# A change to a kernel

A Trainium2 kernel in Tile for eight cores. Each change is traced through the code before it is run; then its result is given, and at the end why.

## The inputs

From the reference program:

~~~python
D_MODEL = 4096
BATCH = 1
SEQ = 256
DEPTH = 1
MLA_HEADS = 16
Q_LORA_RANK = 1024
KV_LORA_RANK = 512
QK_NOPE_DIM = 128
QK_ROPE_DIM = 64
QK_HEAD_DIM = QK_NOPE_DIM + QK_ROPE_DIM
V_HEAD_DIM = 128
MLA_WIDTH = MLA_HEADS * V_HEAD_DIM
ROPE_THETA = 10000.0
Q_BLOCK = 128
DIL_GROUPS = ((128, 1), (512, 4), (2048, 16))
N_DIL_GROUPS = 3
DSWA_HEADS_PER_GROUP = 8
DSWA_HEADS = N_DIL_GROUPS * DSWA_HEADS_PER_GROUP
DSWA_HEAD_DIM = 128
DSWA_QKV_WIDTH = DSWA_HEADS * DSWA_HEAD_DIM
DSWA_WIDTH = DSWA_HEADS_PER_GROUP * DSWA_HEAD_DIM
REL_BUCKETS = 32
REL_MAX_DISTANCE = 1024
DEEPNORM_ALPHA = (2.0 * DEPTH) ** 0.25
DEEPNORM_BETA = (8.0 * DEPTH) ** -0.25
LN_EPS = 1e-5
RMS_EPS = 1e-6
NEG_INF = -1e30
IN_SPLITS = (
    Q_LORA_RANK,
    KV_LORA_RANK + QK_ROPE_DIM,
    DSWA_QKV_WIDTH,
    DSWA_QKV_WIDTH,
    DSWA_QKV_WIDTH,
    MLA_WIDTH,
    DSWA_WIDTH,
    D_MODEL,
    D_MODEL,
)
IN_WIDTH = sum(IN_SPLITS)
DSWA_V_START = IN_OFFSETS[3]
~~~

The reference program's inputs, by name, type and shape, before any split over the cores:

~~~text
x: bfloat16 [1, 256, 4096]
emb_ln_g: bfloat16 [4096]
emb_ln_b: bfloat16 [4096]
rel_bias: bfloat16 [32, 24]
w_in: bfloat16 [1, 4096, 22080]
q_a_norm_g: bfloat16 [1, 1024]
w_q_b: bfloat16 [1, 1024, 3072]
kv_a_norm_g: bfloat16 [1, 512]
w_kv_b: bfloat16 [1, 512, 4096]
w_o_mla: bfloat16 [1, 2048, 4096]
w_o_dswa: bfloat16 [1, 1024, 4096]
w_out: bfloat16 [1, 4096, 4096]
ln_g: bfloat16 [1, 4096]
ln_b: bfloat16 [1, 4096]
~~~

## The kernel

This version passes the check below.

~~~python
import math
import numpy as np
import ml_dtypes
from concourse import mybir, bass
BF = mybir.dt.bfloat16
F32 = mybir.dt.float32
ACT = mybir.ActivationFunctionType
ALU = mybir.AluOpType
AX = mybir.AxisListType
EN = mybir.EngineType
CORES = ("core_a", "core_b", "hbm")
GROUP = [list(range(8))]
ALPHA = 2.0 ** 0.25
S, D = 256, 4096
O_KV, O_DQ, O_DK, O_DV = 1024, 1600, 4672, 7744
O_GM, O_GD, O_RM, O_RD = 10816, 12864, 13888, 17984
def input_shard_spec():
    return {
        "x": (None, None, CORES),
        "emb_ln_g": (CORES,),
        "emb_ln_b": (CORES,),
        "w_q_b": (None, None, CORES),
        "w_kv_b": (None, None, CORES),
        "w_o_mla": (None, None, CORES),
        "w_o_dswa": (None, None, CORES),
        "w_out": (None, None, CORES),
        "rel_bias": (None, CORES),
        "ln_g": (None, CORES),
        "ln_b": (None, CORES),
    }
def _bias_select():
    rel = np.arange(-255, 256)
    n = np.abs(rel)
    nf = np.maximum(n, 1).astype(np.float32)
    large = 8 + (np.log(nf / np.float32(8)) / np.float32(math.log(1024 / 8)) * np.float32(8)).astype(np.int32)
    large = np.minimum(large, 15)
    bucket = np.where(rel > 0, 16, 0) + np.where(n < 8, n, large)
    m = np.zeros((35, 511), np.float32)
    m[bucket, np.arange(511)] = 1.0
    for g, (w, dil) in enumerate(((128, 1), (512, 4), (2048, 16))):
        half = w // (2 * dil)
        ok = (n % dil == 0) & (n // dil <= half)
        m[32 + g] = ~ok
    return m.astype(ml_dtypes.bfloat16)
def _group_select():
    m = np.zeros((3, 24), np.float32)
    for h in range(24):
        m[h // 8, h] = -1e30
    return m.astype(ml_dtypes.bfloat16)
def _rope_table():
    pos = np.arange(S, dtype=np.float32)
    inv = (1.0 / (np.float32(10000.0) ** (np.arange(0, 64, 2, dtype=np.float32) / np.float32(64)))).astype(np.float32)
    ang = (pos[:, None] * inv[None, :]).astype(np.float32)
    c, s = np.cos(ang).T, np.sin(ang).T
    cos = np.concatenate([c, c, c, c], 0)
    sin = np.concatenate([s, -s, s, -s], 0)
    return np.stack([cos, sin], 1).astype(np.float32)
def kernel(tc, ins, outs):
    nc = tc.nc
    pid = nc.partition_id()
    v, sc, te, gp, sy = nc.vector, nc.scalar, nc.tensor, nc.gpsimd, nc.sync
    out = outs[0][0]
    x = ins["x"][0]
    win = ins["w_in"][0]
    c_sel = nc.inline_tensor(_bias_select(), "bias_select")
    c_grp = nc.inline_tensor(_group_select(), "group_select")
    c_rope = nc.inline_tensor(_rope_table(), "rope_table")
    eye = np.eye(128, dtype=np.float32)
    c_id = nc.inline_tensor(np.concatenate([eye, eye[::-1]], 1).astype(ml_dtypes.bfloat16), "ident_flip")
    toe = nc.dram_tensor("toeplitz", [3, 511], BF)
    with tc.sbuf_pool(name="lay", bufs=1) as lay, \
            tc.sbuf_pool(name="one", bufs=1) as one, \
            tc.sbuf_pool(name="wp", bufs=7) as wp, \
            tc.sbuf_pool(name="tmp", bufs=2) as tmp, \
            tc.psum_pool(name="acc", bufs=4) as accp, \
            tc.psum_pool(name="att", bufs=2) as attp, \
            tc.psum_pool(name="tp", bufs=2) as tpp, \
            tc.manual_schedule(engines={EN.PE, EN.SP, EN.Activation, EN.DVE}):
        def T(shape, dt, name):
            return one.tile(shape, dt, name=name)
        def L(shape, dt, name, offset):
            return lay.tile(shape, dt, name=name, offset=offset)
        streams = iter(range(99))
        def gather(dst, src):
            with tc.collective(replica_groups=GROUP, shared_outs=[dst], sems=1, stream="s%d" % next(streams)) as cc:
                (r,) = cc.sems
                inc = cc.remote_dma_broadcast_einops(dst, src, remote_sem=r, repeat="R p f -> S p R f")
                cc.wait_inc(r, inc, acquire=[dst])
        def after(inst, other):
            tc.add_manual_dep(inst.ins, other.ins.name,
                              mybir.DependencyInfo(mybir.DependencyClass.Sync, mybir.DependencyReason.DATA),
                              reason="bandwidth")
        xo = L([128, 2, 512], BF, "xo", 66336)
        rows = T([8, 128], BF, "rows")
        rows2 = T([12, 128], BF, "rows2")
        ident_flip = T([128, 256], BF, "ident_flip")
        ident, flip = ident_flip[:, 0:128], ident_flip[:, 128:256]
        sy.dma_start(out=xo[:, 0, :], in_=x[0:128, :])
        sy.dma_start(out=xo[:, 1, :], in_=x[128:256, :])
        sc.dma_start(out=ident_flip[:], in_=c_id[:, :])
        sc.dma_start(out=rows[0:4, :], in_=ins["emb_ln_g"][:].rearrange("(a b) -> a b", b=128))
        sc.dma_start(out=rows[4:8, :], in_=ins["emb_ln_b"][:].rearrange("(a b) -> a b", b=128))
        wqk = L([128, 4, 1600], BF, "wqk", 0)
        def load_wqk(k, n, cols):
            return sy.dma_start(out=wqk[:, k:k + n, cols], in_=win[bass.ds(pid * 512 + k * 128, n * 128), cols]
                                .rearrange("(k p) n -> p k n", p=128))
        load_wqk(0, 1, slice(0, 768))
        load_wqk(1, 1, slice(0, 768))
        def load_w(src, off, width, ks, kc, gates=(), later=None):
            res = []
            for i, k in enumerate(range(0, ks, kc)):
                t = wp.tile([128, kc, width], BF, name="w", tag="w")
                cols = src[k * 128:(k + kc) * 128, :] if off is None else src[k * 128:(k + kc) * 128, bass.ds(off, width)]
                d = sy.dma_start(out=t[:], in_=cols.rearrange("(k p) n -> p k n", p=128))
                for at, g in gates:
                    if at == i:
                        after(d, g)
                if later and later[0] == i:
                    later[1].append(d)
                res.append(t)
            return lambda k: res[k // kc][:, k % kc, :]
        warm = T([128, 512], BF, "warm")
        v.memset(warm[:], 0.0)
        wact = T([128, 1], F32, "wact")
        sc.activation(wact[:], warm[:, 0:1], ACT.Exp)
        def warm_up(widths):
            a = accp.tile([128, 512], F32, name="a", tag="acc")
            for width in widths:
                te.matmul(a[:, 0:width], warm[:, 0:128], warm[:, 0:width], start=True, stop=True)
        warm_up([512] * 7 + [256])
        stp = T([128, 2, 6], F32, "stp")
        for t in range(2):
            bn = v.bn_stats(stp[:, t, :], xo[:, t, :])
        stev = T([128, 8, 2, 6], F32, "stev")
        gather(stev[:].rearrange("p r t f -> p r (t f)"), stp[:].rearrange("p t f -> p (t f)"))
        after(load_wqk(2, 2, slice(0, 768)), bn)
        load_wqk(0, 2, slice(768, 1600))
        load_wqk(2, 2, slice(768, 1600))
        nhalf = T([128, 2], F32, "nhalf")
        gp.memset(nhalf[:], -0.5)
        onesf = T([128, 128], F32, "onesf")
        gp.memset(onesf[:], 1.0)
        onesb = T([128, 1], BF, "onesb")
        gp.memset(onesb[:], 1.0)
        rs = L([128, 8, 442], F32, "rs", 12800)
        gp.memset(rs[:, :, 384:416], 0.0)
        gwb = T([128, 13, 2], F32, "gwb")
        gp.memset(gwb[:, 12, :], 0.0)
        gcol = T([128, 21], F32, "gcol")
        gp.memset(gcol[:, 20:21], 1.0)
        own = T([128, 2, S], BF, "own")
        gp.memset(own[:], 0.0)
        for t in range(2):
            gp.tensor_copy(own[:, t, t * 128:(t + 1) * 128], ident)
        identf = T([128, 128], F32, "identf")
        gp.tensor_copy(identf[:], ident)
        prow = tpp.tile([128, 8], BF, name="prow", tag="tp")
        te.transpose(prow[:], rows[:], ident[0:8, 0:8])
        v.tensor_copy(gcol[:, 0:8], prow[:])
        xg = L([128, 2, 4, 258], BF, "xg", 62208)
        pxs = []
        v.tensor_copy(xg[:, 0, :, 256], gcol[:, 0:4])
        v.tensor_copy(xg[:, 0, :, 257], gcol[:, 4:8])
        gp.memset(xg[:, 1, :, 256:258], 0.0)
        for i in range(2):
            px = tpp.tile([128, 2, S], BF, name="px", tag="tp")
            for k in range(2):
                for t in range(2):
                    te.transpose(px[:, k, t * 128:(t + 1) * 128], xo[:, t, (2 * i + k) * 128:(2 * i + k + 1) * 128], ident)
            for k in range(2):
                sc.activation(xg[:, 0, 2 * i + k, 0:256], px[:, k, :], ACT.Copy, scale=gcol[:, 2 * i + k:2 * i + k + 1])
            pxs.append(px)
        def xg_low(i):
            for k in range(2):
                g = v.scalar_tensor_tensor(xg[:, 1, 2 * i + k, 0:256], pxs[i][:, k, :], gcol[:, 2 * i + k:2 * i + k + 1],
                                           xg[:, 0, 2 * i + k, 0:256], op0=ALU.mult, op1=ALU.subtract)
            return g
        xg_ready = xg_low(0)
        def bias_rows():
            pv = tpp.tile([3, 511], F32, name="pv", tag="tp")
            te.matmul(pv[:], hsel[:], sel[:], start=True, stop=True)
            vb = T([3, 511], BF, "vb")
            sc.copy(vb[:], pv[:])
            sc.dma_start(out=toe[:, :], in_=vb[:])
            prow = tpp.tile([128, 12], BF, name="prow", tag="tp")
            te.transpose(prow[:], rows2[:], ident[0:12, 0:12])
            v.tensor_copy(gcol[:, 8:20], prow[:])
        dq_t = []
        def load_dq(i):
            dq_t.append(wp.tile([128, 8, 384], BF, name="w", tag="w"))
            return sy.dma_start(out=dq_t[-1][:], in_=win[i * 1024:(i + 1) * 1024, bass.ds(pid * 384 + O_DQ, 384)]
                                .rearrange("(k p) n -> p k n", p=128))
        def w_dq(k):
            return dq_t[k // 8][:, k % 8, :]
        after(load_dq(0), xg_ready)
        sel = T([35, 511], BF, "sel")
        sy.dma_start(out=sel[:], in_=c_sel[:, :])
        hsel = T([35, 3], BF, "hsel")
        sy.dma_start(out=hsel[0:32, :], in_=ins["rel_bias"][:, :])
        sy.dma_start(out=hsel[32:35, :], in_=c_grp[:, bass.ds(pid * 3, 3)])
        ropo = T([64, 2, 32], F32, "ropo")
        sy.dma_start(out=ropo[:], in_=c_rope[0:64, :, bass.ds(pid * 32, 32)])
        sy.dma_start(out=rows2[0:8, :], in_=ins["q_a_norm_g"][0].rearrange("(a b) -> a b", b=128))
        sy.dma_start(out=rows2[8:12, :], in_=ins["kv_a_norm_g"][0].rearrange("(a b) -> a b", b=128))
        def qa_tiles(ms, borrowed=0, hook=None):
            accs = {m: (attp.tile([128, 258], F32, name="a2", tag="s") if i < borrowed else
                        accp.tile([128, 258], F32, name="a", tag="acc")) for i, m in enumerate(ms)}
            for k in range(4):
                if k == 3 and hook:
                    hook()
                for hl in range(2):
                    for m in ms:
                        mw = 128 if m < 12 else 64
                        te.matmul(accs[m][0:mw, :], wqk[:, k, m * 128:m * 128 + mw], xg[:, hl, k, :],
                                  start=k == 0 and hl == 0, stop=k == 3 and hl == 1)
            return accs
        def qa_evict(accs):
            for m, a in accs.items():
                mw = 128 if m < 12 else 64
                src = a[0:mw, 0:256].rearrange("p (s t) -> p s t", s=8)
                if m % 2 == 0:
                    d = v.tensor_copy(rs[0:mw, :, m * 32:(m + 1) * 32], src)
                    v.tensor_copy(gwb[0:mw, m, :], a[0:mw, 256:258])
                else:
                    sc.copy(rs[0:mw, :, m * 32:(m + 1) * 32], src)
                    sc.copy(gwb[0:mw, m, :], a[0:mw, 256:258])
            return d
        mv = T([128, 2, 2], F32, "mv")
        stc = T([128, 2, 8, 6], F32, "stc")
        rstd = T([128, 2], F32, "rstd")
        nmr = T([128, 2], F32, "nmr")
        hown = T([128, 2, 512], F32, "hown")
        hto = L([128, 4, S], BF, "hto", 70432)
        v.tensor_copy(stc[:], stev[:].rearrange("p r t f -> p t r f"))
        for t in range(2):
            v.bn_aggr(mv[:, t, :], stc[:, t, :, :])
        v.tensor_scalar(rstd[:], mv[:, :, 1], 1e-5, None, op0=ALU.add)
        gp.tensor_tensor(rstd[:], rstd[:], nhalf[:], op=ALU.pow)
        xg_low(1)
        v.scalar_tensor_tensor(nmr[:], mv[:, :, 0], -1.0, rstd[:], op0=ALU.mult, op1=ALU.mult)
        sc.activation(hown[:, 0, :], xo[:, 0, :], ACT.Identity, bias=nmr[:, 0:1], scale=rstd[:, 0:1])
        v.tensor_scalar(hown[:, 1, :], xo[:, 1, :], mv[:, 1, 0:1], rstd[:, 1:2], op0=ALU.subtract, op1=ALU.mult)
        def h_transposed():
            for t in (1, 0):
                ph = tpp.tile([128, 4, 128], F32, name="ph", tag="tp")
                for k in range(4):
                    te.transpose(ph[:, k, :], hown[:, t, k * 128:(k + 1) * 128], identf[:])
                for k in range(4):
                    dst = hto[:, k, t * 128:(t + 1) * 128]
                    if t == 1:
                        sc.activation(dst, ph[:, k, :], ACT.Identity, bias=gcol[:, 4 + k:5 + k], scale=gcol[:, k:k + 1])
                    else:
                        evicted.append(v.tensor_scalar(dst, ph[:, k, :], gcol[:, k:k + 1], gcol[:, 4 + k:5 + k],
                                                       op0=ALU.mult, op1=ALU.add))
        evicted = []
        first = qa_tiles(range(6), borrowed=2, hook=h_transposed)
        hT = L([128, 32, S], BF, "hT", 29056)
        gather(hT[:].rearrange("p (r k) f -> p r (k f)", k=4), hto[:].rearrange("p k f -> p (k f)"))
        after(load_dq(1), evicted[-1])
        load_dq(2)
        load_dq(3)
        qa_evict({m: first[m] for m in (2, 3, 4, 5, 0, 1)})
        qa_evict(qa_tiles(range(6, 8)))
        bias_rows()
        dgs = T([128, 2, 2, 32], F32, "dgs")
        for t in range(2):
            for i, col in enumerate((mv[:, t, 0:1], rstd[:, t:t + 1])):
                v.tensor_scalar(dgs[:, t, i, :], own[:, t, bass.ds(pid * 32, 32)], col, None, op0=ALU.mult)
        qa_evict(qa_tiles(range(8, 10)))
        pmr = tpp.tile([128, 2, 32], F32, name="pmr", tag="tp")
        for t in range(2):
            te.matmul(pmr[:], onesf[:], dgs[:, t, :, :], start=t == 0, stop=t == 1)
        qa_evict(qa_tiles(range(10, 12)))
        qa_evict(qa_tiles([12]))
        whole = v.tensor_copy(rs[:, :, 416:442], gwb[:].rearrange("p m c -> p (m c)").unsqueeze(1).to_broadcast([128, 8, 26]))
        rcv = L([128, 8, 442], F32, "rcv", 72480)
        with tc.collective(replica_groups=GROUP, shared_outs=[rcv[:]], sems=1, stream="parts") as cc:
            (r,) = cc.sems
            inc = cc.remote_dma_broadcast_einops(rcv[:], rs[:], remote_sem=r, rearrange="R p S f -> S p R f")
            cc.wait_inc(r, inc, acquire=[rcv[:]])
        w_dk = load_w(win, pid * 384 + O_DK, 384, 32, 8, gates=((0, whole),))
        mr = T([128, 2, 32], F32, "mr")
        v.tensor_copy(mr[:], pmr[:])
        bias = T([128, 3, 2, S], BF, "bias")
        tap = toe[:, :]
        for t in range(2):
            src = bass.AP(tap.tensor, 128 - 128 * t, [[1, 128], [511, 3], [1, S]])
            sy.dma_start(out=bias[:, :, t, :], in_=src)
        late = []
        w_dv = load_w(win, pid * 384 + O_DV, 384, 32, 8, later=(3, late))
        wqb = T([128, 8, 384], BF, "wqb")
        sy.dma_start(out=wqb[:], in_=ins["w_q_b"][0].rearrange("(k p) n -> p k n", p=128))
        rope = T([128, 2, S], F32, "rope")
        sy.dma_start(out=rope[:], in_=c_rope[:, :, :])
        wkvb = T([128, 4, 512], BF, "wkvb")
        sy.dma_start(out=wkvb[:], in_=ins["w_kv_b"][0].rearrange("(k p) n -> p k n", p=128))
        w_gm = load_w(win, pid * 256 + O_GM, 256, 32, 16)
        w_gd = load_w(win, pid * 128 + O_GD, 128, 32, 32)
        w_r = [[load_w(win, pid * 512 + (off + 256 * c), 256, 32, 16) for off in (O_RM, O_RD)] for c in range(2)]
        gbo = T([128, 2, 512], BF, "gbo")
        lngb = T([128, 2, 512], BF, "lngb")
        for i, (one_gb, last_gb) in enumerate((("emb_ln_g", "ln_g"), ("emb_ln_b", "ln_b"))):
            sy.dma_start(out=gbo[:, i, :], in_=ins[one_gb][:].partition_broadcast(128))
            sy.dma_start(out=lngb[:, i, :], in_=ins[last_gb][0].partition_broadcast(128))
        wom = L([128, 16, 512], BF, "wom", 0)
        sy.dma_start(out=wom[:], in_=ins["w_o_mla"][0].rearrange("(k p) n -> p k n", p=128))
        def proj(w, cols, hooks={}):
            accs = [accp.tile([128, S], F32, name="a", tag="acc") for _ in cols]
            for c in range(4):
                for c0, a in zip(cols, accs):
                    for k in range(c * 8, c * 8 + 8):
                        te.matmul(a[:], w(k)[:, c0:c0 + 128], hT[:, k, :], start=k == 0, stop=k == 31)
                if c in hooks:
                    hooks[c]()
            return accs
        dqT = T([128, 3, S], BF, "dqT")
        dkT = T([128, 3, S], BF, "dkT")
        dvt = T([128, 2, 384], BF, "dvt")
        def tok(ap, n):
            return ap.unsqueeze(1).to_broadcast([128, n, 32])
        def feat(ap, n):
            return ap.unsqueeze(2).to_broadcast([128, n, 32])
        for j, a in enumerate(proj(w_dq, (0, 128, 256))):
            sc.activation(dqT[:, j, :], a[:], ACT.Copy, scale=128.0 ** -0.5)
        v.tensor_tensor(rcv[:, 0:4, :], rcv[:, 0:4, :], rcv[:, 4:8, :], op=ALU.add)
        v.tensor_tensor(rcv[:, 0:2, :], rcv[:, 0:2, :], rcv[:, 2:4, :], op=ALU.add)
        qk = T([128, 442], F32, "qk")
        v.tensor_tensor(qk[:], rcv[:, 0, :], rcv[:, 1, :], op=ALU.add)
        qk3 = qk[:, 0:416].rearrange("p (m t) -> p m t", t=32)
        gwr = qk[:, 416:442].rearrange("p (m c) -> p m c", c=2)
        u = T([128, 13, 32], F32, "u")
        v.tensor_tensor(u[:], tok(mr[:, 0, :], 13), feat(gwr[:, :, 0], 13), op=ALU.mult)
        v.tensor_tensor(u[:], qk3, u[:], op=ALU.subtract)
        v.tensor_tensor(u[:], u[:], tok(mr[:, 1, :], 13), op=ALU.mult)
        v.tensor_tensor(u[:], u[:], feat(gwr[:, :, 1], 13), op=ALU.add)
        sq = T([128, 12, 32], BF, "sq")
        sc.activation(sq[:], u[:, 0:12, :], ACT.Square)
        kt = T([64, 2, 32], F32, "kt")
        kpo = u[0:64, 12, :]
        v.tensor_tensor(kt[:, 0, :], kpo, ropo[0:64, 0, :], op=ALU.mult)
        v.tensor_tensor(kt[0:32, 1, :], u[32:64, 12, :], ropo[32:64, 1, :], op=ALU.mult)
        v.tensor_tensor(kt[32:64, 1, :], u[0:32, 12, :], ropo[0:32, 1, :], op=ALU.mult)
        v.tensor_tensor(u[0:64, 12, :], kt[:, 0, :], kt[:, 1, :], op=ALU.add)
        kph = T([64, 32], BF, "kph")
        v.tensor_copy(kph[:], u[0:64, 12, :])
        v.tensor_tensor(u[64:128, 12, :], u[0:64, 12, :], kph[:], op=ALU.subtract)
        v.tensor_tensor(u[:, 0:12, :], u[:, 0:12, :], feat(gcol[:, 8:20], 12), op=ALU.mult)
        rr = T([32, 2], F32, "rr")
        dr = T([32, 2, 32], F32, "dr")
        def sums():
            pss = tpp.tile([32, 2], F32, name="pss", tag="tp")
            for m in range(12):
                i = 0 if m < 8 else 1
                te.matmul(pss[:, i:i + 1], sq[:, m, :], onesb[:], start=m in (0, 8), stop=m in (7, 11))
            v.tensor_scalar(rr[:, 0:1], pss[:, 0:1], 1.0 / 1024, 1e-6, op0=ALU.mult, op1=ALU.add)
            v.tensor_scalar(rr[:, 1:2], pss[:, 1:2], 1.0 / 512, 1e-6, op0=ALU.mult, op1=ALU.add)
            gp.tensor_tensor(rr[:], rr[:], nhalf[0:32, :], op=ALU.pow)
            for i in range(2):
                v.tensor_scalar(dr[:, i, :], ident[0:32, 0:32], rr[:, i:i + 1], None, op0=ALU.mult)
        apk = T([128, 2, 13, 32], BF, "apk")
        aev = L([128, 8, 2, 13, 32], BF, "aev", 45824)
        def normed():
            pr = tpp.tile([128, 2, 32], F32, name="pr", tag="tp")
            te.matmul(pr[:], onesf[0:32, :], dr[:], start=True, stop=True)
            v.tensor_tensor(u[:, 0:8, :], u[:, 0:8, :], tok(pr[:, 0, :], 8), op=ALU.mult)
            v.tensor_tensor(u[:, 8:12, :], u[:, 8:12, :], tok(pr[:, 1, :], 4), op=ALU.mult)
            v.tensor_copy(apk[:, 0, :, :], u[:])
            after(late[0], v.tensor_tensor(apk[:, 1, :, :], u[:], apk[:, 0, :, :], op=ALU.subtract))
            gather(aev[:].rearrange("p r h m t -> p r (h m t)"), apk[:].rearrange("p h m t -> p (h m t)"))
        for j, a in enumerate(proj(w_dk, (0, 128, 256), {1: sums, 2: normed})):
            sc.copy(dkT[:, j, :], a[:])
        opf = T([128, 3, 2, 66], F32, "opf")
        opk = opf[:].bitcast(BF)
        mds, ps, pts = {}, {}, {}
        def dil_s(j):
            s = attp.tile([128, 2, S], F32, name="s", tag="s")
            for t in range(2):
                te.matmul(s[:, t, :], dqT[:, j, t * 128:(t + 1) * 128], dkT[:, j, :], start=True, stop=False)
                te.matmul(s[:, t, :], flip, bias[:, j, t, :], start=False, stop=True)
            md = tmp.tile([128, 2, 2], F32, name="md", bufs=3)
            nm = tmp.tile([128, 2], F32, name="nm")
            v.reduce_max(md[:, :, 0], s[:], axis=AX.X)
            v.tensor_scalar(nm[:], md[:, :, 0], -1.0, None, op0=ALU.mult)
            p = tmp.tile([128, 2, S], BF, name="p")
            for t in range(2):
                sc.activation(p[:, t, :], s[:, t, :], ACT.Exp, bias=nm[:, t:t + 1], accum_out=md[:, t, 1:2])
            mds[j], ps[j] = md, p
        def transposed(j, scale=False):
            p = ps[j]
            pT = tpp.tile([128, 2, S], BF, name="pT", tag="tp")
            for t in range(2):
                for kt in range(2):
                    te.transpose(pT[:, kt, t * 128:(t + 1) * 128], p[:, t, kt * 128:(kt + 1) * 128], ident)
            pTs = tmp.tile([128, 2, S], BF, name="pTs", bufs=3)
            v.tensor_copy(pTs[:], pT[:])
            pts[j] = pTs
        def dil_o(j):
            rd = tmp.tile([128, 2], F32, name="rd")
            v.reciprocal(rd[:], mds[j][:, :, 1])
            o = (attp.tile([128, 2, 128], F32, name="o", tag="s") if j < 2 else
                 tpp.tile([128, 2, 128], F32, name="o2", tag="tp"))
            for t in range(2):
                for kt in range(2):
                    te.matmul(o[:, t, :], pts[j][:, kt, t * 128:(t + 1) * 128], dvt[:, kt, j * 128:(j + 1) * 128],
                              start=kt == 0, stop=kt == 1)
            for t in range(2):
                v.tensor_scalar(opk[:, j, t, 0:128], o[:, t, :], rd[:, t:t + 1], None, op0=ALU.mult)
            v.tensor_copy(opf[:, j, :, 64:66], mds[j][:])
        dil_s(0)
        dil_s(1)
        accs = [accp.tile([128, 384], F32, name="a", tag="acc") for _ in range(2)]
        for c in range(4):
            for t in range(2):
                for k in range(c * 8, c * 8 + 8):
                    te.matmul(accs[t][:], hT[:, k, t * 128:(t + 1) * 128], w_dv(k), start=k == 0, stop=k == 31)
            if c == 0:
                transposed(0)
                transposed(1)
                dil_s(2)
            if c == 2:
                transposed(2)
                wpe = L([128, 8, 2, 64], BF, "wpe", 70432)
                sc.copy(wpe[:], wqb[:].rearrange("p k (h n) -> p k h n", h=2)[:, :, :, 128:192])
        for t in range(2):
            sc.copy(dvt[:, t, :], accs[t][:])
        def split(hi, lo, src):
            sc.copy(hi, src)
            v.tensor_tensor(lo, src, hi, op=ALU.subtract)
        qn = L([128, 2, 2, S], BF, "qn", 62208)
        kn = L([128, 2, 2, S], BF, "kn", 64256)
        qpe = T([128, 2, 2, S], BF, "qpe")
        vm = T([128, 2, 2, 128], BF, "vm")
        ta = L([128, 2, S], F32, "ta", 66336)
        def q_pe():
            a = accp.tile([128, S], F32, name="a", tag="acc")
            for k in range(8):
                for hl in range(2):
                    te.matmul(a[:], wpe[:, k, :, :].rearrange("p h n -> p (h n)"), aev[:, :, hl, k, :],
                              start=k == 0 and hl == 0, stop=k == 7 and hl == 1)
            return a
        def q_rope(a):
            v.tensor_tensor(ta[:, 0, :], a[:], rope[:, 0, :], op=ALU.mult)
            for b in range(4):
                o0, i0 = 32 * b, 32 * (b ^ 1)
                v.tensor_tensor(ta[o0:o0 + 32, 1, :], a[i0:i0 + 32, :], rope[i0:i0 + 32, 1, :], op=ALU.mult)
            v.tensor_tensor(ta[:, 0, :], ta[:, 0, :], ta[:, 1, :], op=ALU.add)
            for h in range(2):
                hp = slice(64 * h, 64 * h + 64)
                for half in range(2):
                    sc.copy(qpe[64 * half:64 * half + 64, h, 0, :], ta[hp, 0, :])
                for half in range(2):
                    v.tensor_tensor(qpe[64 * half:64 * half + 64, h, 1, :], ta[hp, 0, :], qpe[hp, h, 0, :], op=ALU.subtract)
        def q_nope(h):
            a = accp.tile([128, S], F32, name="a", tag="acc")
            for k in range(8):
                for hl in range(2):
                    te.matmul(a[:], wqb[:, k, h * 192:h * 192 + 128], aev[:, :, hl, k, :],
                              start=k == 0 and hl == 0, stop=k == 7 and hl == 1)
            split(qn[:, h, 0, :], qn[:, h, 1, :], a[:])
        def k_nope(h):
            a = accp.tile([128, S], F32, name="a", tag="acc")
            for k in range(4):
                for hl in range(2):
                    te.matmul(a[:], wkvb[:, k, h * 256:h * 256 + 128], aev[:, :, hl, 8 + k, :],
                              start=k == 0 and hl == 0, stop=k == 3 and hl == 1)
            split(kn[:, h, 0, :], kn[:, h, 1, :], a[:])
        sgm = T([128, 3, S], F32, "sgm")
        def gate(j, a):
            th = tmp.tile([128, S], F32, name="th", tag="f1", bufs=3)
            sc.activation(th[:], a[:], ACT.Tanh, scale=0.5)
            v.scalar_tensor_tensor(sgm[:, j, :], th[:], 1.0, a[:], op0=ALU.add, op1=ALU.mult)
        a = q_pe()
        for j in range(3):
            dil_o(j)
        q_rope(a)
        oev = L([128, 8, 3, 2, 66], F32, "oev", 16384)
        gather(oev[:].rearrange("p r a t f -> p r (a t f)"), opf[:].rearrange("p a t f -> p (a t f)"))
        ckh = L([128, 4, S], BF, "ckh", 68384)
        for k in range(4):
            sc.copy(ckh[:, k, :].rearrange("p (r t) -> p r t", t=32), aev[:, :, 0, 8 + k, :])
        for j, a in enumerate(proj(w_gm, (0, 128))):
            gate(j, a)
        q_nope(0)
        k_nope(0)
        q_nope(1)
        def mla_s(h):
            s = attp.tile([128, 2, S], F32, name="s", tag="s")
            for t in range(2):
                ts_ = slice(t * 128, (t + 1) * 128)
                for i, (ql, kl) in enumerate(((0, 0), (0, 1), (1, 0))):
                    te.matmul(s[:, t, :], qn[:, h, ql, ts_], kn[:, h, kl, :], start=i == 0, stop=False)
                for ql in range(2):
                    te.matmul(s[:, t, :], qpe[:, h, ql, ts_], aev[:, :, 0, 12, :], start=False, stop=ql == 1)
            mx = tmp.tile([128, 2], F32, name="mx")
            v.reduce_max(mx[:], s[:], axis=AX.X)
            nm = tmp.tile([128, 2], F32, name="nm")
            v.tensor_scalar(nm[:], mx[:], -(192.0 ** -0.5), None, op0=ALU.mult)
            den = tmp.tile([128, 2], F32, name="den")
            p = tmp.tile([128, 2, S], BF, name="p")
            for t in range(2):
                sc.activation(p[:, t, :], s[:, t, :], ACT.Exp, bias=nm[:, t:t + 1], scale=192.0 ** -0.5,
                              accum_out=den[:, t:t + 1])
            rd = tmp.tile([128, 2], F32, name="rd")
            v.reciprocal(rd[:], den[:])
            for t in range(2):
                v.tensor_scalar(p[:, t, :], p[:, t, :], rd[:, t:t + 1], None, op0=ALU.mult)
            ps["m", h] = p
        gam = T([128, 2, S], BF, "gam")
        def mla_o(h):
            o = attp.tile([128, S], F32, name="o", tag="s")
            for kt in range(2):
                te.matmul(o[:], vm[:, kt, h, :], pts["m", h][:, kt, :], start=kt == 0, stop=kt == 1)
            v.scalar_tensor_tensor(gam[:, h, :], sgm[:, h, :], 0.5, o[:], op0=ALU.mult, op1=ALU.mult)
        k_nope(1)
        wv = wkvb[:].rearrange("p k (h n) -> p k h n", h=2)[:, :, :, 128:256]
        for t in range(2):
            a = accp.tile([128, 2, 128], F32, name="a", tag="acc")
            for k in range(4):
                te.matmul(a[:], ckh[:, k, t * 128:(t + 1) * 128], wv[:, k, :, :], start=k == 0, stop=k == 3)
            sc.copy(vm[:, t, :, :], a[:])
        mla_s(0)
        mla_s(1)
        gev = L([128, 8, 2, S], BF, "gev", 72480)
        def mla_out():
            mla_o(0)
            mla_o(1)
            gather(gev[:].rearrange("p r a f -> p r (a f)"), gam[:].rearrange("p a f -> p (a f)"))
        minef = T([128, 3, 2, 66], F32, "minef")
        mine = minef[:].bitcast(BF)
        bmb = T([128, 2, 128], BF, "bmb")
        def mixture():
            oflat = oev[:].rearrange("p r a t f -> p (r a t f)")
            for g in range(3):
                v.tensor_copy(minef[:, g, :, :].rearrange("p t f -> p (t f)"), oflat[:, bass.ds(pid * 132 + g * 1056, 132)])
            mden = minef[:, :, :, 64:66]
            M = T([128, 2], F32, "M")
            v.tensor_tensor(M[:], mden[:, 0, :, 0], mden[:, 1, :, 0], op=ALU.max)
            v.tensor_tensor(M[:], M[:], mden[:, 2, :, 0], op=ALU.max)
            eg = T([128, 3, 2], F32, "eg")
            for g in range(3):
                v.tensor_tensor(eg[:, g, :], mden[:, g, :, 0], M[:], op=ALU.subtract)
            sc.activation(eg[:], eg[:], ACT.Exp)
            v.tensor_tensor(eg[:], eg[:], mden[:, :, :, 1], op=ALU.mult)
            es = T([128, 2], F32, "es")
            v.reduce_sum(es[:], eg[:].rearrange("p g t -> p t g"), axis=AX.X)
            v.reciprocal(es[:], es[:])
            for g in range(3):
                v.tensor_tensor(eg[:, g, :], eg[:, g, :], es[:], op=ALU.mult)
            bm = T([128, 2, 128], F32, "bm")
            for t in range(2):
                v.tensor_scalar(bm[:, t, :], mine[:, 0, t, 0:128], eg[:, 0, t:t + 1], None, op0=ALU.mult)
                v.scalar_tensor_tensor(bm[:, t, :], mine[:, 1, t, 0:128], eg[:, 1, t:t + 1], bm[:, t, :],
                                       op0=ALU.mult, op1=ALU.add)
                v.scalar_tensor_tensor(bmb[:, t, :], mine[:, 2, t, 0:128], eg[:, 2, t:t + 1], bm[:, t, :],
                                       op0=ALU.mult, op1=ALU.add)
        gate(2, proj(w_gd, (0,), {2: lambda: transposed(("m", 0))})[0])
        wod = L([128, 8, 512], BF, "wod", 16384)
        sy.dma_start(out=wod[:], in_=ins["w_o_dswa"][0].rearrange("(k p) n -> p k n", p=128))
        wo_r = ins["w_out"][0].rearrange("(r c p) n -> c p r n", c=4, p=128)
        w_out = []
        for c in range(4):
            t = wp.tile([128, 8, 512], BF, name="w", tag="w")
            sy.dma_start(out=t[:], in_=wo_r[c])
            w_out.append(t)
        rT = L([128, 8, S], BF, "rT", 84768)
        def merge_gate(i, cc, hooks={}):
            for j, a in enumerate(proj(w_r[cc][i], (0, 128), hooks)):
                sc.activation(rT[:, 4 * i + 2 * cc + j, :], a[:], ACT.Tanh, scale=0.5)
        mev = [L([128, 8, S], BF, "mev%d" % c, 45824 + 4096 * c) for c in range(4)]
        def y(c):
            am = accp.tile([128, S], F32, name="a", tag="acc")
            for k in range(16):
                te.matmul(am[:], wom[:, k, c * 128:(c + 1) * 128], gev[:, k // 2, k % 2, :], start=k == 0, stop=k == 15)
            ad = accp.tile([128, S], F32, name="a", tag="acc")
            for k in range(8):
                te.matmul(ad[:], wod[:, k, c * 128:(c + 1) * 128], dev[:, k, :], start=k == 0, stop=k == 7)
            m1 = tmp.tile([128, S], F32, name="m1", tag="f1", bufs=3)
            m2 = tmp.tile([128, S], F32, name="m2", tag="f1", bufs=3)
            mg = tmp.tile([128, S], BF, name="mg")
            v.scalar_tensor_tensor(m1[:], rT[:, c, :], 1.0, am[:], op0=ALU.add, op1=ALU.mult)
            v.scalar_tensor_tensor(m2[:], rT[:, 4 + c, :], 1.0, ad[:], op0=ALU.add, op1=ALU.mult)
            v.tensor_tensor(mg[:], m1[:], m2[:], op=ALU.add)
            gather(mev[c][:], mg[:])
        gad = T([128, S], BF, "gad")
        dev = L([128, 8, S], BF, "dev", 80672)
        def mixed():
            pb = tpp.tile([128, S], BF, name="pb", tag="tp")
            for t in range(2):
                te.transpose(pb[:, t * 128:(t + 1) * 128], bmb[:, t, :], ident)
            v.scalar_tensor_tensor(gad[:], sgm[:, 2, :], 0.5, pb[:], op0=ALU.mult, op1=ALU.mult)
            gather(dev[:], gad[:])
        merge_gate(0, 0, {0: lambda: transposed(("m", 1)), 1: mla_out, 2: mixture})
        merge_gate(1, 0, {1: mixed})
        merge_gate(0, 1)
        merge_gate(1, 1)
        for t in range(2):
            v.tensor_tensor(hown[:, t, :], hown[:, t, :], gbo[:, 0, :], op=ALU.mult)
            v.tensor_tensor(hown[:, t, :], hown[:, t, :], gbo[:, 1, :], op=ALU.add)
            v.tensor_scalar(hown[:, t, :], hown[:, t, :], ALPHA, None, op0=ALU.mult)
        for c in range(4):
            y(c)
        def w_out_mm(a, t, c, cols):
            for rr in range(8):
                te.matmul(a[:], mev[c][:, rr, t * 128:(t + 1) * 128], w_out[c][:, rr, cols],
                          start=c == 0 and rr == 0, stop=c == 3 and rr == 7)
        stores = []
        def finish(t, accs, halves):
            z = L([128, 512], F32, "z%d" % t, 2048 * t)
            sz = tmp.tile([128, 2, 6], F32, name="sz")
            for i, cs in enumerate(halves):
                v.scalar_tensor_tensor(z[:, cs], accs[i], 0.5, hown[:, t, cs], op0=ALU.mult, op1=ALU.add)
                bn = v.bn_stats(sz[:, i, :], z[:, cs])
            szev = tmp.tile([128, 8, 2, 6], F32, name="szev")
            gather(szev[:].rearrange("p r i f -> p r (i f)"), sz[:].rearrange("p i f -> p (i f)"))
            mz = tmp.tile([128, 2], F32, name="mz")
            v.bn_aggr(mz[:], szev[:].rearrange("p r i f -> p (r i) f"))
            rz = tmp.tile([128, 1], F32, name="rz")
            v.tensor_scalar(rz[:], mz[:, 1:2], 1e-5, None, op0=ALU.add)
            gp.tensor_tensor(rz[:], rz[:], nhalf[:, 0:1], op=ALU.pow)
            zn = L([128, 2, 256], BF, "zn%d" % t, 4096 + 1024 * t)
            for cs in halves:
                v.scalar_tensor_tensor(z[:, cs], z[:, cs], mz[:, 0:1], lngb[:, 0, cs], op0=ALU.subtract, op1=ALU.mult)
            for i, cs in enumerate([slice(0, 256), slice(256, 512)]):
                v.scalar_tensor_tensor(zn[:, i, :], z[:, cs], rz[:], lngb[:, 1, cs], op0=ALU.mult, op1=ALU.add)
                zev = L([128, 8, 256], BF, "zev%d%d" % (t, i), 29056 + 4096 * (2 * t + i))
                gather(zev[:], zn[:, i, :])
                stores.append((sy, sc)[i].dma_start(
                    out=out[t * 128:(t + 1) * 128, :].rearrange("p (r h f) -> h p r f", h=2, f=256)[i], in_=zev[:]))
            return bn
        a0 = accp.tile([128, 512], F32, name="a", tag="acc")
        for c in range(4):
            w_out_mm(a0, 0, c, slice(0, 512))
        halves = [slice(0, 256), slice(256, 512)]
        finish(0, [a0[:, cs] for cs in halves], halves)
        halves = [slice(0, 384), slice(384, 512)]
        a1 = []
        for cs in halves:
            a1.append(accp.tile([128, cs.stop - cs.start], F32, name="a", tag="acc"))
            for c in range(4):
                w_out_mm(a1[-1], 1, c, cs)
        after(stores[1], finish(1, [a[:] for a in a1], halves))
~~~

## The check

Each version is built for the chip and then run in the instruction-level simulator with its race detector on. The run must end, and the outputs must be finite and agree with the reference within bounds. A version can fail by a data race, a semaphore race, a deadlock, NaN or inf, wrong values, a read of memory that it has not written, or a refusal by the build. The simulator fills memory that was never written with NaN and refuses most reads of bytes that still belong to an earlier tile. Tile gives a tile its slot at its first write; tiles of one tag take their slots in the order in which the code first writes them, while other ready work may be reordered; a deadlock over slots is found when the kernel is built. The race detector takes semaphore waits and drains, with what follows from them, as order. Queue order serves between TensorE's matmuls and transposes, except in the row-tile case below; on another engine it does not order a compute instruction's write after an earlier compute instruction's read, whatever the distance. It also counts as data races, when nothing orders them, two engines on one PSUM bank and 32-partition quadrant, reads included; two matmuls from different row tiles of one tiling mode into one bank and quadrant; and two Pool instructions in which different Q7 cores both read or both write the same 16 partitions, the cores being counted from each operand's start partition. A wait on an engine's compute instruction covers its earlier compute instructions. Most reads of SBUF or PSUM bytes last written under another tensor's name are refused, padding included.

## Change 1, to the kernel above

~~~diff
--- before.py
+++ after.py
@@ -2,6 +2,7 @@
 import numpy as np
 import ml_dtypes
 from concourse import mybir, bass
+from concourse.libnrt import PhysicalAddress, get_dma_mask_from_physical, logical_to_physical_core_id
 BF = mybir.dt.bfloat16
 F32 = mybir.dt.float32
 ACT = mybir.ActivationFunctionType
@@ -604,6 +605,8 @@
                 te.matmul(a[:], mev[c][:, rr, t * 128:(t + 1) * 128], w_out[c][:, rr, cols],
                           start=c == 0 and rr == 0, stop=c == 3 and rr == 7)
         stores = []
+        zevs = [L([128, 2, 8, 256], BF, "zev%d" % t, 29056 + 8192 * t) for t in range(2)]
+        v.memset(zevs[1][:], 0.0)
         def finish(t, accs, halves):
             z = L([128, 512], F32, "z%d" % t, 2048 * t)
             sz = tmp.tile([128, 2, 6], F32, name="sz")
@@ -620,12 +623,34 @@
             zn = L([128, 2, 256], BF, "zn%d" % t, 4096 + 1024 * t)
             for cs in halves:
                 v.scalar_tensor_tensor(z[:, cs], z[:, cs], mz[:, 0:1], lngb[:, 0, cs], op0=ALU.subtract, op1=ALU.mult)
-            for i, cs in enumerate([slice(0, 256), slice(256, 512)]):
-                v.scalar_tensor_tensor(zn[:, i, :], z[:, cs], rz[:], lngb[:, 1, cs], op0=ALU.mult, op1=ALU.add)
-                zev = L([128, 8, 256], BF, "zev%d%d" % (t, i), 29056 + 4096 * (2 * t + i))
-                gather(zev[:], zn[:, i, :])
-                stores.append((sy, sc)[i].dma_start(
-                    out=out[t * 128:(t + 1) * 128, :].rearrange("p (r h f) -> h p r f", h=2, f=256)[i], in_=zev[:]))
+            zev = zevs[t]
+            cols = [slice(0, 256), slice(256, 512)]
+            dsts = [out[t * 128:(t + 1) * 128, :].rearrange("p (r h f) -> h p r f", h=2, f=256)[i] for i in range(2)]
+            def scaled(i):
+                v.scalar_tensor_tensor(zn[:, i, :], z[:, cols[i]], rz[:], lngb[:, 1, cols[i]], op0=ALU.mult, op1=ALU.add)
+            if t == 0:
+                for i in range(2):
+                    scaled(i)
+                    gather(zev[:, i, :, :], zn[:, i, :])
+                    stores.append((sy, sc)[i].dma_start(out=dsts[i], in_=zev[:, i, :, :]))
+                return bn
+            for i in range(2):
+                scaled(i)
+            with tc.collective(replica_groups=GROUP, shared_outs=[zev[:]], sems=2, stream="last") as cc:
+                for arm in tc.SwitchCoreId([EN.Pool]):
+                    rank = arm.logical % 8
+                    chip = [logical_to_physical_core_id(arm.logical - rank + q, arm.node_id_4) for q in range(8)]
+                    to = PhysicalAddress.from_phys(chip[0], node_id=arm.node_id_4)
+                    mask = get_dma_mask_from_physical(chip[rank], chip[0])
+                    for i in range(2):
+                        cc.remote_dma(zev[:, i, rank, :], zn[:, i, :], remote_sem=cc.sems[i], pid=to.pnc,
+                                      routing_id=to.rid, dma_engine_mask=mask)
+                    if rank == 0:
+                        got = sum(bin(get_dma_mask_from_physical(q, chip[0])).count("1") for q in chip)
+                        for i in range(2):
+                            cc.wait_inc(cc.sems[i], got, acquire=[zev[:, i, :, :]])
+                for i in range(2):
+                    (sy, sc)[i].dma_start(out=dsts[i], in_=zev[:, i, :, :])
             return bn
         a0 = accp.tile([128, 512], F32, name="a", tag="acc")
         for c in range(4):
~~~

### Trace

1. The diff by hunk.
 - Hunk 1 imports `PhysicalAddress`, `get_dma_mask_from_physical` and `logical_to_physical_core_id`.
 - Hunk 2 makes `zevs`, two tiles [128, 2, 8, 256] BF at bytes 29056 and 37248 of pool `lay`, and adds `v.memset(zevs[1][:], 0.0)` on DVE.
 - Hunk 3 replaces the tail of `finish`. For t = 0 the two gathers and stores stay, with halves of one tile as destinations. For t = 1 there is one collective with two semaphores, a Pool switch over core ids, `remote_dma` to `chip[0]`, a wait in the rank 0 arm only, and two stores on every core. `stores` then has two entries instead of four.

2. Space and aliasing. A new tile is 2·8·256·2 = 8192 bytes per partition. `zevs[0]` covers 29056 to 37248 and `zevs[1]` covers 37248 to 45440. The four old tiles were 4096 bytes each at 29056, 33152, 37248 and 41344, so the union is the same. `hT` is 32·256·2 = 16384 bytes at 29056 and ends at 45440. `oev` is 8·3·2·66·4 = 12672 bytes at 16384 and ends at 29056. `mev0` starts at 45824. Only `hT` shares these bytes, so no growth and no new neighbour arises.

3. Can the memset meet live `hT` bytes or stall DVE? The last readers of `hT` are the matmuls of `merge_gate(1, 1)`, traced before `for c in range(4): y(c)`. The memset follows the `y` evictions in the DVE order, and those evictions already need `rT` from the gates. PE therefore does not need the memset in order to finish with `hT`. The tile takes its slot at this first write, after the `hT` release. No cycle forms. A memset of bf16 zero to SBUF on VectorE is a legal operation.

4. Tile t = 0. For i = 0 and 1, `scaled(i)` writes `zn[:, i, :]`, and `gather(zev[:, i, :, :], zn[:, i, :])` writes [128, 8, 256] from [128, 256]. `dsts[i]` is [128, 8, 256] by "h p r f" with index i, matching the source. Both gathers now target one tile in disjoint halves, i·4096 to (i+1)·4096 bytes. Could the second gather wait on the first store? The bytes differ; even if it did, the first store does not depend on the second gather, so no cycle follows. `bn` is returned as before.

5. `after(stores[1], finish(1, ...))`. `stores[1]` is still the ACT store for t = 0, i = 1. It waits for the last `bn_stats` of t = 1. Before that `bn` stand the PE products, the z evictions and `bn_stats`, none of which stands behind this store on ACT. The new t = 1 stores are traced after that `bn`. The index stays in range with two entries.

6. Tile t = 1, sending. Both `scaled(i)` writes precede the collective, so `zn` is whole. In an arm with rank r, `zev[:, i, r, :]` is [128, 256], as is `zn[:, i, :]`. For r = 0 the slot is at bytes 0 and 4096 of the tile; for r = 3, 1536 and 5632; for r = 7, 3584 and 7680. Eight ranks fill 8·512 = 4096 bytes per half on core 0, without overlap.

7. Can a peer's write land before core 0's memset is done? The tile is named in `shared_outs=[zev[:]]`, the same declaration through which the other collectives make a peer's buffer ready, and the memset is a recorded earlier write of that tile. The declaration makes readiness follow the memset locally. The ready mechanism's own lines are left out; nothing printed breaks it.

8. Semaphore count. Sender q to core 0 uses `get_dma_mask_from_physical(chip[q], chip[0])`, and `got` sums the bit counts of those eight masks. With 16 engines in each mask it would be 128, and with 2 it would be 16. Each half has its own `cc.sems[i]`, so the increments of half 1 cannot satisfy the wait for half 0. The Trainium skill's DMA page says each participating engine posts a +1 after its own data, and an ordinary local DMA is topped up to 16. Whether `remote_dma` posts one per mask bit is decided in lines that are left out. `got` is written on that basis, consistently for all senders.

9. Reads by the stores on core 0. `cc.wait_inc(..., acquire=[zev[:, i, :, :]])` on Pool stands before the SP and ACT stores, and the stores read the acquired bytes. A dependency from the Pool switch to each store follows, so core 0 reads complete data.

10. Cores 1 to 7. Their arms contain only two sends and no wait, because the wait sits under `if rank == 0:`. Do they read unwritten bytes? `v.memset(zevs[1][:], 0.0)` wrote all 8192 bytes under this tile's name, so the store reads finite zeros. Does anything overwrite them? Every `remote_dma` is addressed with `to = PhysicalAddress.from_phys(chip[0], ...)`. Nothing is ever sent to cores 1 to 7 here, so no race, no NaN and no hang arises on them.

11. What those cores store. `(sy, sc)[i].dma_start(out=dsts[i], in_=zev[:, i, :, :])` stands outside the rank test, so it runs on all eight cores. On core 0, rows 128 to 255 of `out` receive the gathered result. On core 5, for example, the same rows, all 4096 columns, receive zeros. Before the change each core gathered every rank's slice and each core's `out` was complete.

12. Does another line repair rows 128 to 255 on cores 1 to 7? The t = 0 stores cover `out[0:128]` only. No later write to `out` exists. If `out` is separate per core, seven of the eight copies hold 128·4096 zeros where normalised values belong. If it were one shared buffer, zeros and values would contend. Only a comparison confined to core 0 would hide this. Which cores' outputs are compared is left out; the check speaks of "the outputs" agreeing with the reference, and `input_shard_spec` gives no output placement.

13. Weighing. Synchronisation, bytes, shapes and space close. The riskiest new synchronisation is the remote write into the memset tile, held by `shared_outs=[zev[:]]`. The certain effect is zeros in half of `out` on seven cores, on every schedule. The zero fill appears chosen to keep those copies finite, which leaves open that only core 0 is compared. Taking the outputs of all eight cores as checked, finite wrong values are forecast, with a considerable chance of passing if core 0 alone counts.

Verdict before the run: it gives wrong values (chance of passing: 45 in 100).

### Result

The version passed the check.

## Why change 1 passed

A near version read memory that it had not written, or went out of bounds:

~~~text
concourse.bass_interp.WorkerFailure: Worker process crashed during simulation: 2 (exit code 1), 3 (exit code 1), 4 (exit code 1), 5 (exit code 1), 6 (exit code 1), 7 (exit code 1), 8 (exit code 1)
Worker 2 raised RuntimeError: Attempt to read data for sbuf tensor zev1_1836 (id: 165) accessed memory that's potentially conflicting with
- hT_301 (line 83, id: 34)
(The other workers' errors are in this exception's `raised`, and on stderr.)
~~~

From that version to this one:

~~~diff
--- before.py
+++ after.py
@@ -606,4 +606,6 @@
                           start=c == 0 and rr == 0, stop=c == 3 and rr == 7)
         stores = []
+        zevs = [L([128, 2, 8, 256], BF, "zev%d" % t, 29056 + 8192 * t) for t in range(2)]
+        v.memset(zevs[1][:], 0.0)
         def finish(t, accs, halves):
             z = L([128, 512], F32, "z%d" % t, 2048 * t)
@@ -622,5 +624,5 @@
             for cs in halves:
                 v.scalar_tensor_tensor(z[:, cs], z[:, cs], mz[:, 0:1], lngb[:, 0, cs], op0=ALU.subtract, op1=ALU.mult)
-            zev = L([128, 2, 8, 256], BF, "zev%d" % t, 29056 + 8192 * t)
+            zev = zevs[t]
             cols = [slice(0, 256), slice(256, 512)]
             dsts = [out[t * 128:(t + 1) * 128, :].rearrange("p (r h f) -> h p r f", h=2, f=256)[i] for i in range(2)]
~~~

The easiest place to break is the pair of t = 1 stores on cores 1 to 7. Every `remote_dma` goes to `chip[0]`, so on the other seven cores nothing arrives in `zevs[1]`, yet `in_=zev[:, i, :, :]` is read outside `if rank == 0:`. The line that keeps this right is `v.memset(zevs[1][:], 0.0)`: it writes all 8192 bytes under that tile's own name.

The near version lacks it. There workers 2 to 8, seven of eight, crashed. The one error printed, worker 2's, is a read of `zev1_1836` in bytes that conflict with `hT_301`; `hT` fills 29056 to 45440 and this tile lies at 37248 to 45440. The workers' numbering is not printed, but seven fits the cores that receive nothing. The rule is the check's: most reads of bytes last written under another tensor's name are refused, and the store's read is one of them.

No core hangs. The rank 0 arm alone announces `got`; a store after the join waits for the largest total, and the join pads the other arms up to it. On core 0 the eight sends fill each half, and each half has its own semaphore.

Rows 128 to 255 on cores 1 to 7 are therefore stored as zeros. Since the version passed, the comparison likely does not take those copies; no printed line says which it takes. No run on a chip is shown.

The trace in hindsight. Step 13 went wrong: "Taking the outputs of all eight cores as checked". Step 12 had just recorded that the compared copies are "left out", so the forecast of wrong values rested on an unseen rule. The printed code pointed the other way without proving it: all sends go to `chip[0]`, only the rank 0 arm announces a count, and the memset serves only to make the other copies readable and finite. Together these suggest a design that needs one core's result.

Step 9 is false in its reason: "on Pool stands before the SP and ACT stores". As called here, `cc.wait_inc` executes nothing and holds no engine; the later stores, which read the bytes in `acquire=[zev[:, i, :, :]]`, wait for the count themselves. Step 1's "a wait in the rank 0 arm only" and step 10's "no wait" rest on the same misreading.

Step 10 closed "no hang" without asking what a store after the join waits for on a core whose arm announces nothing. The padding at the join answers that.

Steps 2 and 6 recount correctly, and step 10 did name the memset as the guard on unwritten bytes.

To carry over. When a gather to all cores becomes a send to one core but every core still stores the buffer, check that each non-receiving core has written those bytes under that tile's name, and what its stores wait for after the join. Establish which core's output is compared before calling the other copies wrong.
